# A change to a kernel

A Trainium2 kernel in Tile. Each change is traced through the code before it is run; then its result is given, and at the end why.

## The inputs

From the reference program:

~~~python
D_MODEL = 1024
BATCH = 1
SEQ = 256
DEPTH = 2
CHUNK = 64
WINDOW = 128
WIN_CHUNKS = WINDOW // CHUNK
BAND = (WIN_CHUNKS + 1) * CHUNK
HEAD_DIM = 64
ATTN_WIDTH = D_MODEL // 2
N_Q_HEADS = ATTN_WIDTH // HEAD_DIM
N_KV_HEADS = N_Q_HEADS // 4
KV_WIDTH = N_KV_HEADS * HEAD_DIM
LRU_WIDTH = D_MODEL
LRU_BLOCKS = 16
LRU_BLOCK = LRU_WIDTH // LRU_BLOCKS
CONV_WIDTH = 4
LRU_C = 8.0
N_MEM = 256
MEM_HEADS = 4
MEM_WIDTH = D_MODEL // 2
MEM_HEAD_DIM = MEM_WIDTH // MEM_HEADS
N_BRANCH = 3
D_FF = 11 * D_MODEL // 4
EPS = 1e-6
IN_WIDTH = ATTN_WIDTH + 2 * KV_WIDTH + 2 * LRU_WIDTH + MEM_WIDTH + N_BRANCH * D_MODEL
kernel_name = 'hybrid_swa_rglru_memory_macaron'
~~~

The reference program's inputs, by name, type and shape:

~~~text
x: float32 [1, 256, 1024]
mem: float32 [1, 256, 1024]
ffn1_norm: float32 [2, 1024]
ffn1_w_gate: float32 [2, 1024, 2816]
ffn1_w_up: float32 [2, 1024, 2816]
ffn1_w_down: float32 [2, 2816, 1024]
mix_norm: float32 [2, 1024]
w_in: float32 [2, 1024, 6400]
gate_bias: float32 [2, 3072]
attn_sinks: float32 [2, 8]
w_attn_out: float32 [2, 512, 1024]
conv_w: float32 [2, 4, 1024]
conv_b: float32 [2, 1024]
lru_wa: float32 [2, 16, 64, 64]
lru_ba: float32 [2, 1024]
lru_wx: float32 [2, 16, 64, 64]
lru_bx: float32 [2, 1024]
lru_lambda: float32 [2, 1024]
w_lru_out: float32 [2, 1024, 1024]
mem_norm: float32 [2, 1024]
w_mem_kv: float32 [2, 1024, 1024]
w_mem_out: float32 [2, 512, 1024]
w_out: float32 [2, 1024, 1024]
ffn2_norm: float32 [2, 1024]
ffn2_w_gate: float32 [2, 1024, 2816]
ffn2_w_up: float32 [2, 1024, 2816]
ffn2_w_down: float32 [2, 2816, 1024]
final_norm: float32 [1024]
~~~

## The kernel

This version passes the check below.

~~~python
import numpy as np
import concourse.bass as bass
import concourse.bacc as bacc
import concourse.tile as tile
from concourse import mybir
from concourse.bass_utils import run_bass_kernel_spmd
F32 = mybir.dt.float32
F32R = mybir.dt.float32r
I32 = mybir.dt.int32
AF = mybir.ActivationFunctionType
ALU = mybir.AluOpType
AX = mybir.AxisListType
D = 1024
S = 256
DEPTH = 2
KT = D // 128
D_FF = 2816
FT = D_FF // 128
N_MEM = 256
NQ = 8
HB = 8
EPS = 1e-6
BIG = 1e30
NBLK = 2 * 1728
NSLAB = NBLK // HB
WIN_SCALE = 0.125
MEM_SCALE = 128.0 ** -0.5
AHEAD = 3
LOAD_AHEAD = 5
C_Q, C_K, C_V, C_XR, C_YR, C_CQ, C_G = 0, 512, 640, 768, 1792, 2816, 3328
VEC8 = ("ffn1_norm", "mix_norm", "ffn2_norm", "mem_norm", "conv_b", "lru_ba", "lru_bx", "lru_lambda")
def vec_layout():
    off, n = {}, 0
    for l in range(DEPTH):
        for v in VEC8:
            off[v, l] = n
            n += 8
        off["gate_bias", l] = n
        n += 24
        off["conv_w", l] = n
        n += 32
        off["attn_sinks", l] = n
        n += 8
    off["final_norm", 0] = n
    n += 8
    return off, n
VOFF, NVEC = vec_layout()
def cols(c):
    return slice(c, c + 128)
class Halves:
    def __init__(self, t, nm, n=KT):
        self.slots = [t.big(nm, F32R, (128, 4, 2, 256)) for _ in range((n + 3) // 4)]
    def both(self, k):
        return self.slots[k // 4][:, k % 4, :, :].rearrange("p a n -> p (a n)")
    def hi(self, k, n=1):
        return self.part(k, n, 0)
    def lo(self, k, n=1):
        return self.part(k, n, 1)
    def part(self, k, n, i):
        s = self.slots[k // 4]
        return s[:, k % 4, i, :] if n == 1 else s[:, k % 4:k % 4 + n, i, :]
class Trunk:
    def __init__(self, tc, xT, memT, wpack, pk, const, outT):
        self.tc, self.nc = tc, tc.nc
        self.xT, self.memT, self.wpack, self.pkd, self.constd, self.outT = xT, memT, wpack, pk, const, outT
        self.order = []
        self.prepped = 0
        self.wtiles = {}
        self.dmaed = 0
        self.stages = {}
        self.now = 0
        self.tasks = []
        self.uid = 0
    def name(self, s):
        self.uid += 1
        return f"{s}_{self.uid}"
    def pools(self, ctx):
        tc = self.tc
        e = ctx.enter_context
        self.pc = e(tc.tile_pool(name="const", bufs=1))
        self.pbig = e(tc.tile_pool(name="big", bufs=14))
        self.ph4 = e(tc.tile_pool(name="h4", bufs=3))
        self.ps2 = e(tc.tile_pool(name="s2", bufs=4))
        self.ps1 = e(tc.tile_pool(name="s1", bufs=3))
        self.psm = e(tc.tile_pool(name="sm", bufs=2))
        self.pst = e(tc.tile_pool(name="stage", bufs=5))
        self.phl = e(tc.tile_pool(name="hl", bufs=5))
        self.pmm = e(tc.tile_pool(name="mm", bufs=3, space=bass.MemoryType.PSUM))
        self.patt = e(tc.tile_pool(name="att", bufs=2, space=bass.MemoryType.PSUM))
    def big(self, nm, dt=F32, shape=(128, 8, 256)):
        return self.pbig.tile(list(shape), dt, tag="big", name=self.name(nm))
    def h4(self, nm, dt=F32, shape=(128, 4, 256)):
        return self.ph4.tile(list(shape), dt, tag="h4", name=self.name(nm))
    def s2(self, nm, dt=F32, shape=(128, 2, 256)):
        return self.ps2.tile(list(shape), dt, tag="s2", name=self.name(nm))
    def s1(self, nm, dt=F32, shape=(128, 256)):
        return self.ps1.tile(list(shape), dt, tag="s1", name=self.name(nm))
    def sm(self, nm, shape=(128, 4)):
        return self.psm.tile(list(shape), F32, tag="sm_" + nm, name=self.name(nm))
    def mm(self, nm):
        return self.pmm.tile([128, 2, 2, 256], F32, tag="mm", name=self.name(nm))
    def att(self, nm):
        return self.patt.tile([128, 512], F32, tag="att", name=self.name(nm))
    def vec(self, v, l, i=None, n=8):
        o = VOFF[v, l]
        return self.pk[:, o:o + n] if i is None else self.pk[:, o + i:o + i + 1]
    def at(self, delay, fn, *a):
        self.uid += 1
        self.tasks.append((self.now + delay, self.uid, lambda: fn(*a)))
    def tick(self):
        self.now += 1
        while True:
            due = sorted(t for t in self.tasks if t[0] <= self.now)
            if not due:
                return
            self.tasks.remove(due[0])
            due[0][2]()
    def flush(self):
        self.now -= 1
        self.tick()
    def load(self, n=1):
        s = self.dmaed
        self.dmaed += 1
        st = self.pst.tile([128, HB * 128], F32, tag="stage", name=f"st_{s}")
        self.stages[s] = st
        for i in range(n):
            c = slice(i * HB * 128 // n, (i + 1) * HB * 128 // n)
            self.nc.sync.dma_start(st[:, c], self.wpack[s][:, c])
            yield
    def prep(self, n=1):
        nc = self.nc
        s = self.prepped
        self.prepped += 1
        while self.dmaed < min(s + LOAD_AHEAD, NSLAB):
            list(self.load())
        st = self.stages.pop(s)
        hi = self.phl.tile([128, HB * 128], F32R, tag="hi", name=f"whi_{s}")
        lo = self.phl.tile([128, HB * 128], F32R, tag="lo", name=f"wlo_{s}")
        self.wtiles[s] = (hi, lo)
        for i in range(n):
            c = slice(i * HB * 128 // n, (i + 1) * HB * 128 // n)
            nc.scalar.activation(hi[:, c], st[:, c], AF.Copy)
            nc.vector.tensor_tensor(lo[:, c], st[:, c], hi[:, c].bitcast(F32), op=ALU.subtract)
            yield
    def block(self, w, l, rows, cls, n=1):
        i = len(self.order)
        s, j = divmod(i, HB)
        if j == 0:
            while self.prepped <= min(s + AHEAD, NSLAB - 1):
                list(self.prep())
            self.tick()
        for m in range(n):
            self.order.append((w, l, rows, slice(cls.start + 128 * m, cls.start + 128 * m + 128) if n > 1 else cls))
        hi, lo = self.wtiles[s]
        c = slice(j * 128, (j + n) * 128)
        return hi[:, c], lo[:, c]
    def gemm(self, out, blocks, X, ks=None):
        n = len(blocks)
        both = out.rearrange("p a n -> p (a n)")
        for k in range(n) if ks is None else ks:
            hi, lo = self.block(*blocks[k])
            mm = self.nc.tensor.matmul
            mm(both, hi, X.both(k), start=(k == 0), stop=False)
            mm(out[:, 0, :], lo, X.hi(k), start=False, stop=(k == n - 1))
    def pair(self, nm, mk, X):
        ps = self.mm(nm)
        for m in range(2):
            self.gemm(ps[:, m, :, :], mk(m), X)
        return ps
    def singles(self, nm, mk, X):
        mm = self.nc.tensor.matmul
        for m in range(2):
            out = self.mm(nm)[:, 0, 0, :]
            blocks = mk(m)
            for k, b in enumerate(blocks):
                hi, lo = self.block(*b)
                mm(out, hi, X.hi(k), start=(k == 0), stop=False)
                mm(out, hi, X.lo(k), start=False, stop=False)
                mm(out, lo, X.hi(k), start=False, stop=(k == len(blocks) - 1))
            yield m, out
    def two_pairs(self, nm, mk0, mk1, X, start=False):
        ps = [self.mm(nm) for _ in range(2)]
        tiles = [(p[:, m, :, :], mk(m)) for p, mk in zip(ps, (mk0, mk1)) for m in range(2)]
        if start:
            for k in range(KT):
                for out, blocks in tiles:
                    self.gemm(out, blocks, X, [k])
            return ps
        for ks in (range(KT - 2), range(KT - 2, KT)):
            for out, blocks in tiles[:3]:
                self.gemm(out, blocks, X, ks)
        self.gemm(*tiles[3], X)
        return ps
    def join(self, dst, ps, then=None, late=False):
        self.nc.scalar.copy(dst, ps[:, :, 1, :])
        def add():
            self.nc.vector.tensor_tensor(dst, ps[:, :, 0, :], dst, op=ALU.add)
            if then:
                then()
        add() if late else self.at(1, add)
    def split(self, src, X, k, n, delay=None):
        hi = lambda: self.nc.scalar.activation(X.hi(k, n), src, AF.Copy)
        lo = lambda: self.nc.vector.tensor_tensor(X.lo(k, n), src, X.hi(k, n).bitcast(F32), op=ALU.subtract)
        if delay is None:
            hi()
            lo()
        else:
            self.at(delay, hi)
            self.at(delay + 1, lo)
    def rstd_a(self, parts, root=False):
        ps = self.att("stat")
        for t in range(2):
            for i, a in enumerate(parts):
                self.nc.tensor.matmul(ps[:, t:t + 1], a[:, 128 * t:128 * t + 128], self.ones[:, 0:1],
                                      start=(i == 0), stop=(i == len(parts) - 1))
        r, v, t = (self.sm(s, (128, 2)) for s in ("r", "v", "t"))
        V = self.nc.vector
        V.tensor_scalar(v, ps[:, 0:2], 1.0 / D, EPS, op0=ALU.mult, op1=ALU.add)
        if root:
            self.nc.scalar.activation(t, v, AF.Sqrt)
            V.reciprocal(r, t)
        else:
            V.tensor_scalar(t.bitcast(I32), v.bitcast(I32), 1, None, op0=ALU.logical_shift_right)
            V.tensor_scalar(r.bitcast(I32), t.bitcast(I32), -1, 0x5F3759DF, op0=ALU.mult, op1=ALU.add)
        for _ in range(1 if root else 3):
            V.tensor_tensor(t, r, r, op=ALU.mult)
            V.scalar_tensor_tensor(t, t, -0.5, v, op0=ALU.mult, op1=ALU.mult)
            V.scalar_tensor_tensor(r, t, 1.5, r, op0=ALU.add, op1=ALU.mult)
        return r
    def rstd_b(self, r, R=None):
        ps = self.att("rst")
        for t in range(2):
            self.nc.tensor.matmul(ps[:, 128 * t:128 * t + 128], r[:, t:t + 1].to_broadcast([128, 128]), self.ident,
                                  start=True, stop=True)
        if R is not None:
            self.nc.vector.tensor_copy(R, ps[:, 0:256])
        return ps[:, 0:256]
    class Norm:
        def __init__(self, t, vname, l, split=True):
            self.t, self.acc, self.R, self.v, self.l, self.waiting = t, None, None, vname, l, []
            self.xs, self.sq = None, []
            if split:
                self.xs = Halves(t, "xs")
        def hi_tiles(self, x, k0, n):
            for k in range(k0, k0 + n):
                self.t.nc.scalar.activation(self.xs.hi(k), x[:, k, :], AF.Copy, scale=self.t.vec(self.v, self.l, k))
        def lo_tiles(self, x, k0, n):
            for k in range(k0, k0 + n):
                self.t.nc.vector.scalar_tensor_tensor(
                    self.xs.lo(k), x[:, k, :], self.t.vec(self.v, self.l, k), self.xs.hi(k).bitcast(F32),
                    op0=ALU.mult, op1=ALU.subtract)
        def square(self, x, p):
            sq = self.t.s2("sq")
            self.sq.append(sq)
            self.t.nc.scalar.activation(sq, x[:, 2 * p:2 * p + 2, :], AF.Square)
        def add(self):
            t = self.t
            parts = [self.sq[0][:, m, :] for m in range(2)]
            self.sq.pop(0)
            if self.acc is None:
                self.acc = t.ps1.tile([128, 256], F32, tag="acc", name=t.name("acc"), bufs=1)
            else:
                parts = [self.acc] + parts
            a = parts[0]
            for b in parts[1:]:
                t.nc.vector.tensor_tensor(self.acc, a, b, op=ALU.add)
                a = self.acc
        def on_pair(self, x, p):
            t = self.t
            if self.xs is not None:
                t.at(1, self.hi_tiles, x, 2 * p, 2)
                t.at(1 if p == 2 else 2, self.lo_tiles, x, 2 * p, 2)
            t.at(1, self.square, x, p)
            t.at(3, self.add)
        def on_last(self, x, k):
            self.hi_tiles(x, k, 1)
            self.lo_tiles(x, k, 1)
            if k == KT - 1:
                self.t.at(1, self.square, x, 3)
                self.t.at(2, self.add)
        def then(self, a, b):
            self.t.at(a, self.a)
            self.t.at(b, self.b)
        def a(self):
            self.r = self.t.rstd_a([self.acc])
        def b(self):
            self.R = self.t.ps1.tile([128, 256], F32, tag="R", name=self.t.name("R"), bufs=2)
            self.t.rstd_b(self.r, self.R)
            self.R2 = self.R.unsqueeze(1).to_broadcast([128, 2, 256])
            for f in self.waiting:
                f()
        def when(self, f):
            if self.R is None:
                self.waiting.append(f)
            else:
                f()
    def start(self):
        nc = self.nc
        warm = self.sm("warm")
        nc.gpsimd.memset(warm, 1.0)
        nc.scalar.activation(warm, warm, AF.Silu)
        zero = self.s1("zero")
        nc.vector.memset(zero, 0.0)
        ps = self.att("warm")
        for _ in range(9):
            nc.tensor.matmul(ps[:, 0:128], zero[:, 0:128], zero[:, 128:256], start=True, stop=True)
        self.pk = self.pc.tile([128, NVEC], F32, name="pk")
        g = self.pk[:, 0:8]
        self.x = self.big("x")
        n0 = self.Norm(self, "ffn1_norm", 0)
        self.cst = self.pc.tile([128, 640], F32, name="cst")
        self.ones, self.ident, self.dist = self.cst[:, 0:128], self.cst[:, 128:256], self.cst[:, 256:640]
        ld = lambda p: nc.sync.dma_start(self.x[:, 2 * p:2 * p + 2, :], self.xT[:, 2 * p:2 * p + 2, :])
        ld(0)
        nc.scalar.dma_start(g, self.pkd[:, 0:8])
        for p in range(4):
            list(self.load(2))
            if p < 3:
                ld(p + 1)
        list(self.load())
        nc.sync.dma_start(self.cst, self.constd)
        nc.sync.dma_start(self.pk[:, 8:], self.pkd[:, 8:])
        for p in range(4):
            for k in (2 * p, 2 * p + 1):
                if k % 2:
                    nc.vector.tensor_scalar(n0.xs.hi(k), self.x[:, k, :], g[:, k:k + 1], None, op0=ALU.mult)
                else:
                    nc.scalar.activation(n0.xs.hi(k), self.x[:, k, :], AF.Copy, scale=g[:, k:k + 1])
            n0.lo_tiles(self.x, 2 * p, 2)
            list(self.prep(4 if p == 0 else 2))
        for p in range(4):
            self.at(1, n0.square, self.x, p)
            self.at(1 + p // 2, n0.add)
        n0.then(6, 8)
        return n0
    def lru_consts(self):
        nc, V = self.nc, self.nc.vector
        lc = self.pc.tile([128, 10, 8 * DEPTH], F32, name="lc")
        col = iter(range(10))
        t = lambda nm: lc[:, next(col), :]
        y, ab, z, s, s2, w, acc = (t(f"lc{i}") for i in range(7))
        self.cv, self.cvn, self.cv2 = t("cv"), t("cvn"), t("cv2")
        for l in range(DEPTH):
            V.tensor_scalar(y[:, 8 * l:8 * l + 8], self.vec("lru_lambda", l), -1.0, None, op0=ALU.mult)
        N = 9
        def step1():
            V.scalar_tensor_tensor(ab, y, -1.0, y, op0=ALU.mult, op1=ALU.max)
            nc.scalar.activation(z, ab, AF.Exp, scale=-1.0)
        def step2():
            V.tensor_scalar(s, z, 2.0, None, op0=ALU.add)
            V.reciprocal(w, s)
            V.tensor_tensor(s, z, w, op=ALU.mult)
            V.tensor_tensor(s2, s, s, op=ALU.mult)
            V.tensor_scalar(acc, s2, 1.0 / (2 * N + 1), 1.0 / (2 * N - 1), op0=ALU.mult, op1=ALU.add)
        def series(ks):
            for k in ks:
                V.tensor_tensor(acc, acc, s2, op=ALU.mult)
                V.tensor_scalar(acc, acc, 1.0 / (2 * k + 1), None, op0=ALU.add)
        def step3():
            V.tensor_tensor(acc, acc, s, op=ALU.mult)
            V.tensor_scalar(y, y, 0.0, None, op0=ALU.max)
            V.scalar_tensor_tensor(acc, acc, 2.0, y, op0=ALU.mult, op1=ALU.add)
            V.tensor_scalar(self.cv, acc, -8.0, None, op0=ALU.mult)
            V.tensor_scalar(self.cvn, acc, 8.0, None, op0=ALU.mult)
            V.tensor_scalar(self.cv2, acc, -16.0, None, op0=ALU.mult)
        step1()
        self.at(1, step2)
        self.at(3, series, range(N - 2, N - 5, -1))
        self.at(5, series, range(N - 5, N - 8, -1))
        self.at(7, series, range(N - 8, -1, -1))
        self.at(9, step3)
    def load_mem(self):
        self.mem = self.big("mem")
        self.nc.sync.dma_start(self.mem, self.memT)
    def mem_norm(self):
        n = self.Norm(self, "mem_norm", 0, split=False)
        self.load_mem()
        for p in range(4):
            self.at(5 + p, n.square, self.mem, p)
            self.at(6 + p, n.add)
        def b():
            self.Rm = self.pc.tile([128, 256], F32, name="Rm")
            self.rstd_b(n.r, self.Rm)
        self.at(11, n.a)
        self.at(14, b)
    def mem_split(self, l):
        m = self.mem
        n = self.Norm(self, "mem_norm", l)
        for p in range(4):
            mp = m[:, 2 * p:2 * p + 2, :]
            R2 = self.Rm.unsqueeze(1).to_broadcast([128, 2, 256])
            self.at(2 * p, lambda mp=mp: self.nc.vector.tensor_tensor(mp, mp, R2, op=ALU.mult))
            self.at(2 * p + 3, n.hi_tiles, m, 2 * p, 2)
            self.at(2 * p + 4, n.lo_tiles, m, 2 * p, 2)
        self.mn = n.xs
    def ffn(self, l, w, norm, nxt, last=False):
        nc, V = self.nc, self.nc.vector
        h = Halves(self, "h", FT)
        kb = lambda nm, fp: (lambda m: [(f"{w}_{nm}", l, cols(128 * k), cols(128 * (2 * fp + m))) for k in range(KT)])
        def gate(pg):
            g = self.s2("g")
            def rest():
                V.tensor_tensor(g, g, norm.R2, op=ALU.mult)
                self.at(1, lambda: nc.scalar.activation(g, g, AF.Silu))
            self.join(g, pg, lambda: norm.when(rest))
            return g
        def up(pu, g, fp):
            u = self.s2("u")
            if fp == FT // 2 - 1:
                self.join(u, pu, late=True)
                V.tensor_tensor(u, u, g, op=ALU.mult)
                self.at(1, self.split, u, h, 2 * fp, 2)
                return
            def rest():
                self.at(2, lambda: V.tensor_tensor(u, u, g, op=ALU.mult))
                self.split(u, h, 2 * fp, 2, delay=3)
            self.join(u, pu, lambda: norm.when(rest))
        for fp in range(FT // 2):
            if fp == 0:
                pg, pu = self.two_pairs("pgu", kb("w_gate", fp), kb("w_up", fp), norm.xs, start=not self.order)
                g = gate(pg)
            else:
                g = gate(self.pair("pg", kb("w_gate", fp), norm.xs))
                pu = self.pair("pu", kb("w_up", fp), norm.xs)
            up(pu, g, fp)
        n = self.Norm(self, *nxt)
        down = lambda mp: (lambda m: [(f"{w}_w_down", l, cols(128 * f), cols(128 * (2 * mp + m))) for f in range(FT)])
        if last:
            return self.finish(n, norm, down, h)
        for mp in range(4):
            self.half_step(mp, self.pair("pd", down(mp), h), norm, n)
        return n
    def half_step(self, p, ps, norm, n, then=None):
        V = self.nc.vector
        xp = self.x[:, 2 * p:2 * p + 2, :]
        d = self.s2("d")
        self.nc.scalar.copy(d, ps[:, :, 1, :])
        def add():
            V.tensor_tensor(d, ps[:, :, 0, :], d, op=ALU.add)
            V.scalar_tensor_tensor(d, d, 0.5, norm.R2, op0=ALU.mult, op1=ALU.mult)
            if p == 3:
                for m in range(2):
                    V.tensor_tensor(xp[:, m, :], xp[:, m, :], d[:, m, :], op=ALU.add)
                    n.on_last(self.x, 6 + m)
                return
            V.tensor_tensor(xp, xp, d, op=ALU.add)
            n.on_pair(self.x, p)
            if then:
                then(p)
        if p == 3:
            add()
        else:
            self.at(1, add)
    def half_single(self, k, ps, norm):
        V = self.nc.vector
        d = self.s1("d")
        V.scalar_tensor_tensor(d, ps, 0.5, norm.R, op0=ALU.mult, op1=ALU.mult)
        V.tensor_tensor(self.x[:, k, :], self.x[:, k, :], d, op=ALU.add)
    def finish(self, n, norm, down, h):
        nc, V, A, G = self.nc, self.nc.vector, self.nc.scalar, self.nc.gpsimd
        x = self.x
        g = lambda k: self.vec("final_norm", 0, k)
        xg = self.big("xg")
        def gain(p):
            for k in (2 * p, 2 * p + 1):
                A.activation(xg[:, k, :], x[:, k, :], AF.Copy, scale=g(k))
        for mp in range(3):
            self.half_step(mp, self.pair("pd", down(mp), h), norm, n, lambda p: self.at(1, gain, p))
        warm = self.sm("warm")
        A.activation(warm, self.ident[:, 0:4], AF.Sqrt)
        sq = self.s2("sq")
        for m, ps in self.singles("pd", down(3), h):
            xk = x[:, 6 + m, :]
            self.half_single(6 + m, ps, norm)
            V.tensor_tensor(sq[:, m, :], xk, xk, op=ALU.mult)
            if m == 0:
                V.tensor_tensor(n.acc, n.acc, sq[:, 0, :], op=ALU.add)
            A.activation(xg[:, 6 + m, :], xk, AF.Copy, scale=g(6 + m))
        while self.tasks:
            self.tick()
        R = self.rstd_b(self.rstd_a([n.acc, sq[:, 1, :]], root=True)).unsqueeze(1).to_broadcast([128, 2, 256])
        for p in range(4):
            xp = xg[:, 2 * p:2 * p + 2, :]
            V.tensor_tensor(xp, xp, R, op=ALU.mult)
            (nc.sync, nc.scalar)[p % 2].dma_start(self.outT[:, 2 * p:2 * p + 2, :], xp)
    def mem_kv(self, l):
        nc = self.nc
        assert len(self.order) % 4 == 0
        self.mkv = self.big("mkv")
        kT = self.mkv[:, 0:4, :]
        v = self.mkv[:, 4:8, :].rearrange("p (t a) n -> p t (a n)", t=2)
        for p in range(2):
            ps = self.pair("mk", lambda m: [("w_mem_kv", l, cols(128 * k), cols(128 * (2 * p + m)))
                                            for k in range(KT)], self.mn)
            self.join(kT[:, 2 * p:2 * p + 2, :], ps)
        ps = self.mm("mv").rearrange("p t a n -> p t (a n)")
        for k in range(KT):
            hi, lo = self.block("w_mem_kv", l, cols(128 * k), cols(512), n=4)
            for t in range(2):
                xh, xl = (a[:, 128 * t:128 * t + 128] for a in (self.mn.hi(k), self.mn.lo(k)))
                nc.tensor.matmul(ps[:, t, :], xh, hi, start=(k == 0), stop=False)
                nc.tensor.matmul(ps[:, t, :], xh, lo, start=False, stop=False)
                nc.tensor.matmul(ps[:, t, :], xl, hi, start=False, stop=(k == KT - 1))
        for t in range(2):
            nc.scalar.copy(v[:, t, :], ps[:, t, :])
        self.mk, self.mv = kT, v
    def mix(self, l, norm, nxt):
        nc, V, A, G = self.nc, self.nc.vector, self.nc.scalar, self.nc.gpsimd
        w = lambda base, p: (lambda m: [("w_in", l, cols(128 * k), cols(base + 128 * (2 * p + m))) for k in range(KT)])
        sl = lambda p: slice(2 * p, 2 * p + 2)
        xr, xc = self.big("xr"), self.big("xc")
        xcs = Halves(self, "xcs")
        def project(dst, ps):
            mult = lambda: V.tensor_tensor(dst, dst, norm.R2, op=ALU.mult)
            self.join(dst, ps, lambda: norm.when(mult))
        def conv(p, ps):
            project(xr[:, sl(p), :], ps)
            xq = slice(2 * p, 2 * p + 2)
            tap = lambda c, i: self.vec("conv_w", l, 8 * i + c)
            def first():
                for c in (2 * p, 2 * p + 1):
                    A.activation(xc[:, c, :], xr[:, c, :], AF.Identity, scale=tap(c, 3), bias=self.vec("conv_b", l, c))
            def others(c):
                for d in (1, 2, 3):
                    V.scalar_tensor_tensor(xc[:, c, d:], xr[:, c, :256 - d], tap(c, 3 - d), xc[:, c, d:],
                                           op0=ALU.mult, op1=ALU.add)
            self.at(3, first)
            self.at(4, others, 2 * p)
            self.at(5, others, 2 * p + 1)
            self.split(xc[:, xq, :], xcs, 2 * p, 2, delay=6)
        for p in range(4):
            conv(p, self.pair("pxr", w(C_XR, p), norm.xs))
        gi, r = self.big("gi"), self.big("r")
        def lru_gates(p):
            ps = self.mm("lg")
            for i, nm in enumerate(("lru_wa", "lru_wx")):
                for m in range(2):
                    c = 2 * p + m
                    hi, lo = self.block(nm, l, None, ("bd", c))
                    mm = nc.tensor.matmul
                    mm(ps[:, i, m, :], hi, xcs.hi(c), start=True, stop=False)
                    mm(ps[:, i, m, :], hi, xcs.lo(c), start=False, stop=False)
                    mm(ps[:, i, m, :], lo, xcs.hi(c), start=False, stop=True)
            for m in range(2):
                c = 2 * p + m
                A.activation(r[:, c, :], ps[:, 0, m, :], AF.Sigmoid, bias=self.vec("lru_ba", l, c))
                A.activation(gi[:, c, :], ps[:, 1, m, :], AF.Sigmoid, bias=self.vec("lru_bx", l, c))
            V.tensor_tensor(gi[:, sl(p), :], gi[:, sl(p), :], xc[:, sl(p), :], op=ALU.mult)
        kv = self.ps2.tile([128, 2, 256], F32, tag="kv", name=self.name("kv"), bufs=1)
        ps = self.pair("pkv", w(C_K, 0), norm.xs)
        project(kv, ps)
        vt = self.ps1.tile([128, 2, 128], F32, tag="vt", name=self.name("vt"), bufs=1)
        def v_transpose():
            ps = self.att("pvt")
            for t in range(2):
                nc.tensor.transpose(ps[:, 128 * t:128 * t + 128], kv[:, 1, 128 * t:128 * t + 128], self.ident)
            A.copy(vt.rearrange("p a n -> p (a n)"), ps[:, 0:256])
        self.at(4, v_transpose)
        qcq = self.big("qcq")
        for p in range(4):
            if p < 2:
                ps = self.pair("pq", lambda m: [("w_in", l, cols(128 * k), ("q", 2 * p + m)) for k in range(KT)], norm.xs)
            else:
                ps = self.pair("pcq", w(C_CQ, p - 2), norm.xs)
            project(qcq[:, sl(p), :], ps)
            lru_gates(p)
        a, ms = self.big("a"), self.big("ms")
        def decay(c):
            cv = lambda t: t[:, 8 * l + c:8 * l + c + 1]
            e2, nth = self.s1("e2"), self.s1("nth")
            A.activation(e2, r[:, c, :], AF.Exp, scale=cv(self.cv2))
            A.activation(nth, r[:, c, :], AF.Tanh, scale=cv(self.cvn))
            A.activation(a[:, c, :], r[:, c, :], AF.Exp, scale=cv(self.cv))
            V.scalar_tensor_tensor(ms[:, c, :], e2, 1.0, nth, op0=ALU.add, op1=ALU.mult)
            if c % 4 == 3:
                V.tensor_scalar(ms[:, c - 3:c + 1, :], ms[:, c - 3:c + 1, :], 0.0, None, op0=ALU.max)
        out = {}
        self.attention_tasks(l, kv, vt, qcq, out)
        for c in range(KT):
            self.at(1 + c, decay, c)
        T_LRU = 21
        yr = self.big("yr")
        hv = lambda q: slice(4 * q, 4 * q + 4)
        def root(q):
            h = hv(q)
            A.activation(ms[:, h, :], ms[:, h, :], AF.Sqrt)
        def drive(q):
            h = hv(q)
            V.memset(ms[:, h, 0:1], 1.0)
            V.tensor_tensor(ms[:, h, :], ms[:, h, :], gi[:, h, :], op=ALU.mult)
        def scan(c):
            V.tensor_tensor_scan(gi[:, c, :], a[:, c, :], ms[:, c, :], 0.0, op0=ALU.mult, op1=ALU.add)
        def gelu(q):
            A.activation(yr[:, hv(q), :], yr[:, hv(q), :], AF.Gelu_apprx_tanh)
        def gated(q):
            h = hv(q)
            if q == 0:
                out["R"] = Halves(self, "R")
            V.tensor_tensor(yr[:, h, :], yr[:, h, :], gi[:, h, :], op=ALU.mult)
            self.split(yr[:, h, :], out["R"], 4 * q, 4, delay=1)
        t0 = T_LRU
        for q in range(2):
            self.at(t0 + q, root, q)
            self.at(t0 + 2 + q, gelu, q)
            self.at(t0 + 2 + 4 * q, drive, q)
            for i in range(4):
                self.at(t0 + 3 + 4 * q + i // 2, scan, 4 * q + i)
            self.at(t0 + 5 + 4 * q, gated, q)
        for p in range(4):
            ps = self.pair("pyr", w(C_YR, p), norm.xs)
            project(yr[:, sl(p), :], ps)
        gates = []
        def sig(g, p):
            for c in (2 * p, 2 * p + 1):
                A.activation(gates[g][:, c, :], gates[g][:, c, :], AF.Sigmoid, bias=self.vec("gate_bias", l, 8 * g + c))
        for i in range(12):
            if i < 8:
                self.at(t0 + 4 + i, sig, i // 4, i % 4)
        for g in range(3):
            gt = self.big(f"g{g}")
            gates.append(gt)
            for p in range(4):
                ps = self.pair("pgt", w(C_G + 1024 * g, p), norm.xs)
                project(gt[:, sl(p), :], ps)
                if g == 2:
                    self.at(3, sig, g, p)
        xm = Halves(self, "m")
        while any(k not in out for k in "ACR"):
            self.tick()
        for p in range(4):
            acc = None
            for nm, gt, X, n in (("w_attn_out", gates[0], out["A"], 4), ("w_mem_out", gates[2], out["C"], 4),
                                 ("w_lru_out", gates[1], out["R"], KT)):
                rows = (lambda k: ("q", k)) if nm == "w_attn_out" else (lambda k: cols(128 * k))
                mk = lambda m: [(nm, l, rows(k), cols(128 * (2 * p + m))) for k in range(n)]
                t = self.s2("gated")
                if p == 3 and gt is gates[1]:
                    ps = self.pair("pbr", mk, X)
                    A.copy(t, ps[:, :, 1, :])
                    for m in range(2):
                        tm = t[:, m, :]
                        V.tensor_tensor(tm, ps[:, m, 0, :], tm, op=ALU.add)
                        V.tensor_tensor(tm, tm, gt[:, 6 + m, :], op=ALU.mult)
                        V.tensor_tensor(tm, tm, acc[:, m, :], op=ALU.add)
                        self.split(tm, xm, 6 + m, 1)
                    continue
                def gated(t=t, gt=gt, acc=acc, p=p):
                    V.tensor_tensor(t, t, gt[:, sl(p), :], op=ALU.mult)
                    if acc is not None:
                        V.tensor_tensor(t, t, acc, op=ALU.add)
                self.join(t, self.pair("pbr", mk, X), gated)
                acc = t
            if p < 3:
                self.split(acc, xm, 2 * p, 2, delay=2)
        n = self.Norm(self, *nxt)
        wo = lambda p: (lambda m: [("w_out", l, cols(128 * k), cols(128 * (2 * p + m))) for k in range(KT)])
        def add(p, ps):
            xp = self.x[:, sl(p), :]
            if p == 3:
                for m in range(2):
                    for i in range(2):
                        V.tensor_tensor(xp[:, m, :], ps[:, m, i, :], xp[:, m, :], op=ALU.add)
                    n.on_last(self.x, 6 + m)
                return
            for i in range(2):
                V.tensor_tensor(xp, ps[:, :, i, :], xp, op=ALU.add)
            n.on_pair(self.x, p)
        for p, ps in enumerate(self.two_pairs("pwo", wo(0), wo(1), xm)):
            add(p, ps)
        for p in (2, 3):
            add(p, self.pair("pwo", wo(p), xm))
        return n
    def attention_tasks(self, l, kv, vt, qcq, out):
        nc, V, A, T, G = self.nc, self.nc.vector, self.nc.scalar, self.nc.tensor, self.nc.gpsimd
        k = kv[:, 0, :]
        sinks = self.vec("attn_sinks", l)
        st = {}
        def win_scores(qt, g, js):
            n = 128 * (qt + 1)
            qs = slice(128 * qt, 128 * qt + 128)
            gp = slice(64 * g, 64 * g + 64)
            P = self.h4("P") if js[0] == 0 else st["w", qt, g]
            st["w", qt, g] = P
            d = self.dist[:, 0:128] if qt == 0 else self.dist[:, 128:384]
            ps = self.att("ws").rearrange("p (a n) -> p a n", n=n)
            for j in js:
                T.matmul(ps[:, j - js[0], :], qcq[gp, j, qs], k[gp, 0:n], start=True, stop=True)
            for j in js:
                V.scalar_tensor_tensor(P[:, j, 0:n], d, -8.0 * 2.0 ** -(4 * g + j + 1), ps[:, j - js[0], :],
                                       op0=ALU.mult, op1=ALU.add)
        def win_max(qt, g):
            n = 128 * (qt + 1)
            P = st["w", qt, g]
            mx, ng, es, den = (self.sm(s) for s in ("mx", "ng", "es", "den"))
            sk = sinks[:, 4 * g:4 * g + 4]
            V.tensor_reduce(mx, P[:, :, 0:n], axis=AX.X, op=ALU.max)
            V.scalar_tensor_tensor(mx, mx, WIN_SCALE, sk, op0=ALU.mult, op1=ALU.max)
            V.tensor_scalar(ng, mx, -1.0, None, op0=ALU.mult)
            V.tensor_tensor(es, sk, mx, op=ALU.subtract)
            st["w", qt, g] = (P, ng, es, den)
        def win_exp(qt, g):
            n = 128 * (qt + 1)
            P, ng, es, den = st["w", qt, g]
            for j in range(4):
                A.activation(P[:, j, 0:n], P[:, j, 0:n], AF.Exp, scale=WIN_SCALE, bias=ng[:, j:j + 1],
                             accum_out=den[:, j:j + 1])
            A.activation(es, es, AF.Exp)
        def normalise(P, den):
            V.reciprocal(den, den)
            V.tensor_tensor(P, P, den.unsqueeze(2).to_broadcast([128, 4, P.shape[2]]), op=ALU.mult)
        def win_norm(qt, g):
            P, ng, es, den = st["w", qt, g]
            V.tensor_tensor(den, den, es, op=ALU.add)
            normalise(P[:, :, 0:128 * (qt + 1)], den)
            st["w", qt, g] = P
        def win_transpose(qt, g):
            P = st.pop(("w", qt, g))
            if "P0" not in st:
                st["P0"] = self.big("PT0", F32, (128, 2, 4, 256))
                st["P1"] = self.h4("PT1", F32, (128, 2, 4, 128))
            for t in range(qt + 1):
                ps = self.att("wt").rearrange("p (a n) -> p a n", n=128)
                for j in range(4):
                    T.transpose(ps[:, j, :], P[:, j, 128 * t:128 * t + 128], self.ident)
                A.copy(st["P0"][:, g, :, 128 * qt:128 * qt + 128] if t == 0 else st["P1"][:, g, :, :], ps)
        def win_values():
            out["A"] = Halves(self, "A", 4)
            ps = self.mm("wv").rearrange("p a b n -> p (a b) n")
            for j in range(4):
                for t in range(2):
                    for g in range(2):
                        gp = slice(64 * g, 64 * g + 64)
                        if t == 0:
                            T.matmul(ps[gp, j, :], vt[:, 0, gp], st["P0"][:, g, j, :], start=True, stop=False)
                        else:
                            T.matmul(ps[gp, j, 128:256], vt[:, 1, gp], st["P1"][:, g, j, :], start=False, stop=True)
            self.split(ps, out["A"], 0, 4, delay=0)
        def mem_scores(qt):
            qs = slice(128 * qt, 128 * qt + 128)
            ng, den = self.sm("ng"), self.sm("den")
            tiles = []
            for i in range(2):
                ps = self.att("ms").rearrange("p (a n) -> p a n", n=256)
                tiles.append(ps)
                for h in range(2):
                    T.matmul(ps[:, h, :], qcq[:, 4 + 2 * i + h, qs], self.mk[:, 2 * i + h, :], start=True, stop=True)
                V.tensor_reduce(ng[:, 2 * i:2 * i + 2], ps, axis=AX.X, op=ALU.max)
            V.tensor_scalar(ng, ng, -MEM_SCALE, None, op0=ALU.mult)
            st["m", qt] = (tiles, ng, den)
        def mem_exp(qt):
            tiles, ng, den = st["m", qt]
            P = self.h4("P")
            for h in range(4):
                A.activation(P[:, h, :], tiles[h // 2][:, h % 2, :], AF.Exp, scale=MEM_SCALE, bias=ng[:, h:h + 1],
                             accum_out=den[:, h:h + 1])
            st["m", qt] = (P, den)
        def mem_norm(qt):
            P, den = st["m", qt]
            normalise(P, den)
            st["m", qt] = P
        def mem_transpose(qt):
            P = st.pop(("m", qt))
            if "M" not in st:
                st["M"] = self.big("MT", F32, (128, 4, 2, 256))
            for t in range(2):
                ps = self.att("mt").rearrange("p (a n) -> p a n", n=128)
                for h in range(4):
                    T.transpose(ps[:, h, :], P[:, h, 128 * t:128 * t + 128], self.ident)
                A.copy(st["M"][:, :, t, 128 * qt:128 * qt + 128], ps)
        def mem_values():
            out["C"] = Halves(self, "C", 4)
            ps = self.mm("mv").rearrange("p a b n -> p (a b) n")
            for h in range(4):
                for t in range(2):
                    T.matmul(ps[:, h, :], self.mv[:, t, 128 * h:128 * h + 128], st["M"][:, h, t, :],
                             start=(t == 0), stop=(t == 1))
            self.split(ps, out["C"], 0, 4, delay=0)
        for (qt, g), ts in (((0, 0), (1, 3, 4, 7)), ((0, 1), (3, 5, 6, 9)), ((1, 0), (10, 12, 13, 15)),
                            ((1, 1), (13, 15, 16, 18))):
            for i in range(qt + 1):
                self.at(ts[0] + i, win_scores, qt, g, range(2 * i, 2 * i + 2) if qt else range(4))
            self.at(ts[0] + qt, win_max, qt, g)
            for t, f in zip(ts[1:], (win_exp, win_norm, win_transpose)):
                self.at(t, f, qt, g)
        for qt, ts in enumerate(((16, 17, 19, 22), (19, 20, 22, 24))):
            for t, f in zip(ts, (mem_scores, mem_exp, mem_norm, mem_transpose)):
                self.at(t, f, qt)
        self.at(20, win_values)
        self.at(26, mem_values)
    def run(self):
        nc = self.nc
        n = self.start()
        for l in range(DEPTH):
            if l == 0:
                self.at(10, self.mem_norm)
                self.at(26, self.mem_split, 0)
                self.at(32, self.lru_consts)
            else:
                self.at(10, self.load_mem)
                self.at(14, self.mem_split, 1)
            n = self.ffn(l, "ffn1", n, ("mix_norm", l))
            n.then(5, 7)
            self.mem_kv(l)
            n = self.mix(l, n, ("ffn2_norm", l))
            n.then(5, 7)
            last = l + 1 == DEPTH
            n = self.ffn(l, "ffn2", n, ("final_norm", 0, False) if last else ("ffn1_norm", l + 1), last)
            if not last:
                n.then(5, 7)
        assert len(self.order) == NBLK
QROWS = [np.r_[64 * j:64 * j + 64, 256 + 64 * j:256 + 64 * j + 64] for j in range(4)]
def pack_weights(order, inp):
    out = np.zeros((NSLAB, 128, HB, 128), np.float32)
    for i, (w, l, rows, cls) in enumerate(order):
        dst = out[i // HB, :, i % HB, :]
        if rows is None:
            c = cls[1]
            dst[0:64, 0:64] = inp[w][l, 2 * c]
            dst[64:128, 64:128] = inp[w][l, 2 * c + 1]
            continue
        if isinstance(rows, tuple):
            rows = QROWS[rows[1]]
        if isinstance(cls, tuple):
            cls = QROWS[cls[1]]
        dst[...] = inp[w][l][rows, cls]
    return out.reshape(NSLAB, 128, HB * 128)
def pack_vectors(inp):
    pk = np.zeros((128, NVEC), np.float32)
    for (v, l), o in VOFF.items():
        if v == "final_norm":
            a = inp[v].reshape(8, 128).T
        elif v == "attn_sinks":
            a = np.broadcast_to(inp[v][l], (128, 8))
        else:
            a = inp[v][l].reshape(-1, 128).T
        pk[:, o:o + a.shape[1]] = a
    return pk
def constants():
    i = np.arange(256)
    dist = np.abs(i[:, None] - i[None, :]).astype(np.float32)
    qc, kc = i[:, None] // 64, i[None, :] // 64
    dist[(kc > qc) | (kc < qc - 2)] = BIG
    return np.concatenate([np.ones((128, 128)), np.eye(128), dist[:128, :128], dist[128:, :]], axis=1).astype(np.float32)
def feature_major(a):
    return np.ascontiguousarray(a.reshape(S, KT, 128).transpose(2, 1, 0))
def kernel(**inputs):
    from contextlib import ExitStack
    inp = {k: np.asarray(v) for k, v in inputs.items()}
    nc = bacc.Bacc("TRN2", target_bir_lowering=False, num_devices=1)
    d_in = lambda nm, shape: nc.dram_tensor(nm, shape, F32, kind="ExternalInput").ap()
    xT, memT = d_in("xT", (128, KT, S)), d_in("memT", (128, KT, N_MEM))
    wpack = d_in("wpack", (NSLAB, 128, HB * 128))
    pk, cst = d_in("pk", (128, NVEC)), d_in("cst", (128, 640))
    outT = nc.dram_tensor("outT", (128, KT, S), F32, kind="ExternalOutput").ap()
    with tile.TileContext(nc) as tc:
        with ExitStack() as ctx:
            t = Trunk(tc, xT, memT, wpack, pk, cst, outT)
            t.pools(ctx)
            ctx.enter_context(tc.manual_schedule())
            t.run()
    arrays = {
        "xT": feature_major(inp["x"][0]),
        "memT": feature_major(inp["mem"][0]),
        "wpack": pack_weights(t.order, inp),
        "pk": pack_vectors(inp),
        "cst": constants(),
    }
    r = run_bass_kernel_spmd(nc, [arrays], core_ids=[0])
    o = np.asarray(r.results[0]["outT"])
    return np.ascontiguousarray(o.transpose(2, 1, 0).reshape(1, S, D))
~~~

## The check

Each version is built for the chip and then run in the instruction-level simulator with its race detector on. The run must end, and the outputs must be finite and agree with the reference within bounds. A version can fail by a data race, a semaphore race, a deadlock, NaN or inf, wrong values, a read of memory that it has not written, or a refusal by the build. The simulator fills memory that was never written with NaN and refuses most reads of bytes that still belong to an earlier tile. Tile gives a tile its slot at its first write; tiles of one tag take their slots in the order in which the code first writes them, while other ready work may be reordered; a deadlock over slots is found when the kernel is built.

## Change 1, to the kernel above

~~~diff
--- before.py
+++ after.py
@@ -213,7 +213,8 @@
             for i, a in enumerate(parts):
                 self.nc.tensor.matmul(ps[:, t:t + 1], a[:, 128 * t:128 * t + 128], self.ones[:, 0:1],
                                       start=(i == 0), stop=(i == len(parts) - 1))
-        r, v, t = (self.sm(s, (128, 2)) for s in ("r", "v", "t"))
+        r = self.psm.tile([128, 2], F32, tag="sm_rstd", name=self.name("rstd"), bufs=3)
+        v, t = self.sm("v", (128, 2)), self.sm("t", (128, 2))
         V = self.nc.vector
         V.tensor_scalar(v, ps[:, 0:2], 1.0 / D, EPS, op0=ALU.mult, op1=ALU.add)
         if root:
@@ -524,10 +525,11 @@
                 for d in (1, 2, 3):
                     V.scalar_tensor_tensor(xc[:, c, d:], xr[:, c, :256 - d], tap(c, 3 - d), xc[:, c, d:],
                                            op0=ALU.mult, op1=ALU.add)
-            self.at(3, first)
-            self.at(4, others, 2 * p)
-            self.at(5, others, 2 * p + 1)
-            self.split(xc[:, xq, :], xcs, 2 * p, 2, delay=6)
+            late = (0, 0, 1, 2)[p]
+            self.at(3 + late, first)
+            self.at(4 + late, others, 2 * p)
+            self.at(5 + late, others, 2 * p + 1)
+            self.split(xc[:, xq, :], xcs, 2 * p, 2, delay=6 + late)
         for p in range(4):
             conv(p, self.pair("pxr", w(C_XR, p), norm.xs))
         gi, r = self.big("gi"), self.big("r")
@@ -545,7 +547,8 @@
                 c = 2 * p + m
                 A.activation(r[:, c, :], ps[:, 0, m, :], AF.Sigmoid, bias=self.vec("lru_ba", l, c))
                 A.activation(gi[:, c, :], ps[:, 1, m, :], AF.Sigmoid, bias=self.vec("lru_bx", l, c))
-            V.tensor_tensor(gi[:, sl(p), :], gi[:, sl(p), :], xc[:, sl(p), :], op=ALU.mult)
+            gx = gi[:, sl(p), :]
+            self.at(2, lambda: V.tensor_tensor(gx, gx, xc[:, sl(p), :], op=ALU.mult))
         kv = self.ps2.tile([128, 2, 256], F32, tag="kv", name=self.name("kv"), bufs=1)
         ps = self.pair("pkv", w(C_K, 0), norm.xs)
         project(kv, ps)
@@ -562,7 +565,7 @@
                 ps = self.pair("pq", lambda m: [("w_in", l, cols(128 * k), ("q", 2 * p + m)) for k in range(KT)], norm.xs)
             else:
                 ps = self.pair("pcq", w(C_CQ, p - 2), norm.xs)
-            project(qcq[:, sl(p), :], ps)
+            self.join(qcq[:, sl(p), :], ps)
             lru_gates(p)
         a, ms = self.big("a"), self.big("ms")
         def decay(c):
@@ -575,7 +578,7 @@
             if c % 4 == 3:
                 V.tensor_scalar(ms[:, c - 3:c + 1, :], ms[:, c - 3:c + 1, :], 0.0, None, op0=ALU.max)
         out = {}
-        self.attention_tasks(l, kv, vt, qcq, out)
+        self.attention_tasks(l, kv, vt, qcq, norm.r, out)
         for c in range(KT):
             self.at(1 + c, decay, c)
         T_LRU = 21
@@ -670,11 +673,19 @@
         for p in (2, 3):
             add(p, self.pair("pwo", wo(p), xm))
         return n
-    def attention_tasks(self, l, kv, vt, qcq, out):
+    def attention_tasks(self, l, kv, vt, qcq, rq, out):
         nc, V, A, T, G = self.nc, self.nc.vector, self.nc.scalar, self.nc.tensor, self.nc.gpsimd
         k = kv[:, 0, :]
         sinks = self.vec("attn_sinks", l)
         st = {}
+        rw, rm, slopes = self.sm("rw", (128, 2)), self.sm("rm", (128, 2)), self.sm("slopes", (128, 16))
+        def factors():
+            V.tensor_scalar(rw, rq, WIN_SCALE, None, op0=ALU.mult)
+            V.tensor_scalar(rm, rq, MEM_SCALE, None, op0=ALU.mult)
+            V.reciprocal(slopes[:, 14:16], rw)
+            for h in range(NQ - 1, -1, -1):
+                V.tensor_scalar(slopes[:, 2 * h:2 * h + 2], slopes[:, 14:16], -(2.0 ** -(h + 1)), None, op0=ALU.mult)
+        factors()
         def win_scores(qt, g, js):
             n = 128 * (qt + 1)
             qs = slice(128 * qt, 128 * qt + 128)
@@ -686,7 +697,8 @@
             for j in js:
                 T.matmul(ps[:, j - js[0], :], qcq[gp, j, qs], k[gp, 0:n], start=True, stop=True)
             for j in js:
-                V.scalar_tensor_tensor(P[:, j, 0:n], d, -8.0 * 2.0 ** -(4 * g + j + 1), ps[:, j - js[0], :],
+                s = 2 * (4 * g + j) + qt
+                V.scalar_tensor_tensor(P[:, j, 0:n], d, slopes[:, s:s + 1], ps[:, j - js[0], :],
                                        op0=ALU.mult, op1=ALU.add)
         def win_max(qt, g):
             n = 128 * (qt + 1)
@@ -694,7 +706,7 @@
             mx, ng, es, den = (self.sm(s) for s in ("mx", "ng", "es", "den"))
             sk = sinks[:, 4 * g:4 * g + 4]
             V.tensor_reduce(mx, P[:, :, 0:n], axis=AX.X, op=ALU.max)
-            V.scalar_tensor_tensor(mx, mx, WIN_SCALE, sk, op0=ALU.mult, op1=ALU.max)
+            V.scalar_tensor_tensor(mx, mx, rw[:, qt:qt + 1], sk, op0=ALU.mult, op1=ALU.max)
             V.tensor_scalar(ng, mx, -1.0, None, op0=ALU.mult)
             V.tensor_tensor(es, sk, mx, op=ALU.subtract)
             st["w", qt, g] = (P, ng, es, den)
@@ -702,7 +714,7 @@
             n = 128 * (qt + 1)
             P, ng, es, den = st["w", qt, g]
             for j in range(4):
-                A.activation(P[:, j, 0:n], P[:, j, 0:n], AF.Exp, scale=WIN_SCALE, bias=ng[:, j:j + 1],
+                A.activation(P[:, j, 0:n], P[:, j, 0:n], AF.Exp, scale=rw[:, qt:qt + 1], bias=ng[:, j:j + 1],
                              accum_out=den[:, j:j + 1])
             A.activation(es, es, AF.Exp)
         def normalise(P, den):
@@ -745,13 +757,13 @@
                 for h in range(2):
                     T.matmul(ps[:, h, :], qcq[:, 4 + 2 * i + h, qs], self.mk[:, 2 * i + h, :], start=True, stop=True)
                 V.tensor_reduce(ng[:, 2 * i:2 * i + 2], ps, axis=AX.X, op=ALU.max)
-            V.tensor_scalar(ng, ng, -MEM_SCALE, None, op0=ALU.mult)
+            V.tensor_scalar(ng, ng, rm[:, qt:qt + 1], -1.0, op0=ALU.mult, op1=ALU.mult)
             st["m", qt] = (tiles, ng, den)
         def mem_exp(qt):
             tiles, ng, den = st["m", qt]
             P = self.h4("P")
             for h in range(4):
-                A.activation(P[:, h, :], tiles[h // 2][:, h % 2, :], AF.Exp, scale=MEM_SCALE, bias=ng[:, h:h + 1],
+                A.activation(P[:, h, :], tiles[h // 2][:, h % 2, :], AF.Exp, scale=rm[:, qt:qt + 1], bias=ng[:, h:h + 1],
                              accum_out=den[:, h:h + 1])
             st["m", qt] = (P, den)
         def mem_norm(qt):
~~~

### Trace

1. The diff, hunk by hunk.
 - `rstd_a`: `r` moves from tag `sm_r` (bufs 2) to `sm_rstd` (bufs 3); `v` and `t` keep their tags.
 - `conv`: pairs 2 and 3 run one and two ticks later, touching `xr`, `xc`, `xcs`.
 - `lru_gates`: the `gi` by `xc` product becomes a task two ticks later.
 - `qcq`: written by `self.join` alone, with no multiply by `norm.R2`.
 - `attention_tasks`: takes `norm.r`; new tiles `rw`, `rm` ([128,2]) and `slopes` ([128,16]), filled by `factors()`.
 - `win_scores`, `win_max`, `win_exp`, `mem_scores`, `mem_exp`: constants become [128,1] columns of these tiles.

2. Is `norm.r` set, and still alive, when `factors()` reads it? After ffn1, `n.then(5, 7)` queues `a` and `b`. `mem_kv` issues 2 pairs of 16 blocks plus 8 calls of 4 blocks, 64 blocks or 8 ticks, so `self.r = self.t.rstd_a([self.acc])` has run before `mix` begins. The next `rstd_a` comes only after `mix`, and the tag has three slots. The read in `factors()` is traced before any later tile takes the slot. The array is in place.

3. Does column `qt` of `r` match the query rows? `ps[:, t:t + 1]` is `a[:, 128 * t:128 * t + 128]` transposed times a column of ones, so partition p of column t belongs to token 128t+p. Scores are `T.matmul(ps[...], qcq[gp, j, qs], k[...])`, with query tokens of tile `qt` on partitions. Raw q gives scores smaller by the factor r, so a per-partition scale `rw = 0.125 r` restores them. The key still carries `norm.R2` through `project(kv, ps)`. The algebra requires the distance slope to be -8·2^-(h+1)/r.

4. Is the deferred convolution ready for the gates? Let N be the tick when `conv(3)` is called. Pair 3 splits at N+8 and N+9. Between stand pkv (2 ticks), four q pairs (8 ticks) and three gate calls of 4 blocks (12 blocks, at least 1 tick), so `lru_gates(3)` is issued at about N+11. Pair 2 was called at N-2, with its lo part at N+6; `lru_gates(2)` comes at about N+9. Pair 1 ends at N+3, before gate 1. Each write precedes its read in the code, so Tile sees the dependency.

5. Can the delayed `gi` product be late or use a wrong `p`? The lambda is made inside `lru_gates(p)`, so `p` and `gx` belong to that call. Gate 3's product runs two ticks after its call; `drive` reads `gi` at `t0 + 2`, with t0 = 21. Nothing else writes `gi` between.

6. Is `qcq` complete for the scores? `join` copies one half and queues the add for the next tick. The window scores use pairs 0 and 1, joined ticks earlier; memory scores start at tick 16, long after pair 3.

7. `factors()` by hand. `V.tensor_scalar(rw, rq, WIN_SCALE, ...)` gives r/8. `V.reciprocal(slopes[:, 14:16], rw)` writes b = 8/r into columns 14 and 15, for query tiles 0 and 1. The loop is `for h in range(NQ - 1, -1, -1)`, so h = 7, 6, ..., 0, and each trip reads `slopes[:, 14:16]`.
 - h = 7: output `slopes[:, 14:16]`, the source itself. Columns 14:16 become -b/256, the right value for head 7.
 - h = 6: the source is now -b/256, so columns 12:14 become (-b/256)(-1/128) = +b/32768. The needed value is -b/128.
 - h = 3: columns 6:8 become +b/4096; needed -b/16.
 - h = 0: columns 0:2 become +b/512; needed -b/2.
 
 Does some line restore the base, or reorder the trips? The reciprocal is written once, and Tile keeps the read after write in code order, so h = 6 must see the overwritten columns. The suspicion stands: seven of eight heads have a slope of wrong sign and size, on every schedule.

8. Effect downstream. `s = 2 * (4 * g + j) + qt` reads head 0 at column `qt`, and so on, the intended indices. Masked distances are `BIG = 1e30`. For head 0 a masked entry becomes +1e30·b/512, a huge positive number, where it should be hugely negative. `V.tensor_reduce(mx, ...)` picks it, and for rows with masked keys the softmax goes onto those keys. Rows 0-63 have keys 64-127 masked in query tile 0; rows 128-191 and 192-255 have a masked chunk in tile 1. Rows 64-127 have none in tile 0 and simply get a wrong bias.

9. Is that finite? All masked entries in a row hold the same P, since adding the score is lost in rounding. `mx` is the rounded product P·rw. If the exponent's affine rounds the product before adding `ng`, the argument is exactly 0 and each masked key gets weight 1: finite and wrong. The Trainium skill's ScalarE page states that the chip's affine is one fused multiply-add with a single rounding; with that, the remainder of the product near 1e27 is large, and exp can give inf, or a zero sum whose reciprocal is inf. Which arithmetic the simulator uses is not shown. The rows without masked keys are finite and wrong in either case.

10. Other new operands. `rw[:, qt:qt+1]`, `rm[...]` and `slopes[:, s:s+1]` are fp32 [128,1] SBUF scalars, a legal scalar operand on both engines. The mixed form in `V.tensor_scalar(ng, ng, rm[...], -1.0, ...)` takes one pointer and one immediate. `scalar_tensor_tensor` still has one PSUM input. Each new tag has two slots and one tile per layer; growth is under 300 bytes per partition.

11. Forecast. Lifetimes, indices, delays and operands close. The one certain fault is the descending loop that overwrites its own base at h = 7, giving wrong slopes for heads 0 to 6 in both layers. The outputs would disagree with the reference; non-finite values are the competing form, depending on the rounding of the affine. Wrong values are ranked first.

Verdict before the run: it gives wrong values (chance of passing: 3 in 100).

### Result

The version produced NaN or inf.

~~~text
NonfiniteError: dt.float32@P_350_2747_set:[[1024, 128], [1, 128]]_acted has 1984 nonfinite elements, 12.109375%
~~~

## Trying a fix

Step 7 found the fault, and step 9 its non-finite form. `P_350_2747` is a 128 by 128 slice; its 1984 elements (12.109375%) equal 31 rows of 64, likely masked keys of query tile 0. Head 7 must be written last.

~~~diff
--- before.py
+++ after.py
@@ -684,5 +684,5 @@
             V.tensor_scalar(rm, rq, MEM_SCALE, None, op0=ALU.mult)
             V.reciprocal(slopes[:, 14:16], rw)
-            for h in range(NQ - 1, -1, -1):
+            for h in range(NQ):
                 V.tensor_scalar(slopes[:, 2 * h:2 * h + 2], slopes[:, 14:16], -(2.0 ** -(h + 1)), None, op0=ALU.mult)
         factors()
~~~

Heads 0 to 6 now write columns 0:14 while 14:16 still hold 8/r; head 7 then scales them in place, elementwise. All slopes become negative, so masked scores are hugely negative and their exponentials vanish. No tile, slot or task is added. The remaining risk is a fault in the raw-query scaling or the later convolution that the early stop hid; the counts in steps 3 to 6 make that small. Chance of passing: 93 in 100.

The patched version passed the check.

The pass confirms that writing head 7 last cures the fault; the patched version was not run on a chip. The whole change is kept, and no overlap is given up. "Head 7 must be written last" holds only while the base sits in columns 14:16. The later convolution and the deferred `gi` product passed together with the rest, so neither is proven alone. A base in columns or a tile of its own would also cure the fault, whatever the order of the trips.

## Why change 1 failed

A tile read gives what the last write in code order left there, and Tile keeps that order for overlapping bytes. A base held among its own results may therefore be overwritten by the last trip that reads it or by a later one, but not by an earlier one. Before the change the slopes were immediates with no base to lose. The code alone makes the failing slopes wrong, so a chip would be harmed too.

The trace in hindsight. Step 7 found the overwritten base, and steps 8 and 9 reached the masked keys and both possible roundings. Step 11 went wrong: "non-finite values are the competing form", with wrong values ranked first.

Step 9 treated the affine as open ("Which arithmetic the simulator uses is not shown"), although the Trainium skill's ScalarE page it cited states one fused rounding for the chip. The quoted sentence is true of the simulator, but the only evidence at hand pointed to the non-finite form, and the run fits a simulator that rounds in the same way.

What was left unfinished was arithmetic: `mx` is rounded by the Vector instruction, then `A.activation(..., scale=rw[:, qt:qt + 1], bias=ng[:, j:j + 1], ...)` forms the product again without that rounding. For head 0 the product is near 1.95e27, where a float32 half step is about 1e20 or less, far above what exp can take, and the sign of the residue varies from row to row with `r`. Over 64 masked rows some positive residues were to be expected, so inf turns up on the way before any output is compared. The check lists that as a failure of its own.

The slope values and the masked rows recount correctly. Step 4 gives the ticks of gates 2 and 3 only as about N+9 and N+11; counted out, they come at N+10 and N+12, which only widens the margin. Step 10's "Each new tag has two slots and one tile per layer" holds for `rw`, `rm` and `slopes` but not for `sm_rstd`, which has three slots and a tile for every `rstd_a` call; this does no harm.

To carry over. When a loop derives several scaled columns from a base held in the same tile, check which trip writes the base columns and what later trips read. Where a mask constant can change sign ahead of a softmax, carry the rounding of maximum and fused affine through to exp before choosing between wrong values and inf.
